# Start of the kernel: spreading c over the partitions through TensorE, a split first modulation row, and modulation semaphores merged

A Trainium2 kernel in raw Bass, reviewed for correctness before it was run.

## The reference

~~~python
import math
import jax, jax.numpy as jnp
from jax import lax
import numpy as np
D_MODEL = 2048
BATCH = 1
SEQ = 512
DEPTH = 1
GRID_W = 64
HEAD_DIM = 128
MIX_WIDTH = D_MODEL
NA_WIDTH = MIX_WIDTH // 2
DA_WIDTH = MIX_WIDTH - NA_WIDTH
NA_HEADS = NA_WIDTH // HEAD_DIM
DA_HEADS = DA_WIDTH // HEAD_DIM
DA_QK_DIM = HEAD_DIM // 2
NA_WIN_ROWS_MAX = 8
NA_WIN_COLS = 16
T5_BUCKETS = 32
T5_MAX_DIST = 128
D_FF = -(-8 * D_MODEL // (3 * 256)) * 256
Q_BLOCK = 128
EPS = 1e-6
PROJ_WIDTH = 3 * NA_WIDTH + 2 * DA_HEADS * 2 * DA_QK_DIM + DA_WIDTH
kernel_name = "hybrid_na_diffattn_adaln_block"
def rms_norm(x, g):
    xf = x.astype(jnp.float32)
    y = xf * lax.rsqrt(jnp.mean(xf * xf, axis=-1, keepdims=True) + EPS)
    return (y * g.astype(jnp.float32)).astype(x.dtype)
def neighbourhood_attention(q, k, v, rpb):
    B, S, H, dh = q.shape
    rows = S // GRID_W
    kr = min(NA_WIN_ROWS_MAX, rows)
    kc = NA_WIN_COLS
    qg = q.reshape(B, rows, GRID_W, H, dh)
    kg = k.reshape(B, rows, GRID_W, H, dh)
    vg = v.reshape(B, rows, GRID_W, H, dh)
    r = jnp.arange(rows)
    row_start = jnp.clip(r - kr // 2, 0, rows - kr)
    key_rows = row_start[:, None] + jnp.arange(kr)[None, :]
    k_band = kg[:, key_rows]
    v_band = vg[:, key_rows]
    cidx = jnp.arange(GRID_W)
    col_start = jnp.clip(cidx - kc // 2, 0, GRID_W - kc)
    in_win = (cidx[None, :] >= col_start[:, None]) & (cidx[None, :] < col_start[:, None] + kc)
    rel_r = key_rows - r[:, None] + NA_WIN_ROWS_MAX - 1
    rel_c = jnp.clip(cidx[None, :] - cidx[:, None], -(kc - 1), kc - 1) + NA_WIN_COLS - 1
    bias = rpb.astype(jnp.float32)[:, rel_r[:, None, :, None], rel_c[None, :, None, :]]
    s = jnp.einsum('brqhd,brjkhd->bhrqjk', qg, k_band).astype(jnp.float32) * (dh ** -0.5)
    s = s + bias[None]
    s = jnp.where(in_win[:, None, :], s, -jnp.inf)
    p = jax.nn.softmax(s.reshape(B, H, rows, GRID_W, kr * GRID_W), axis=-1)
    p = p.reshape(B, H, rows, GRID_W, kr, GRID_W).astype(v.dtype)
    o = jnp.einsum('bhrqjk,brjkhd->brqhd', p, v_band)
    return o.reshape(B, S, H * dh)
def t5_bucket(rel):
    nb = T5_BUCKETS // 2
    ret = jnp.where(rel > 0, nb, 0)
    n = jnp.abs(rel)
    max_exact = nb // 2
    nf = jnp.maximum(n, 1).astype(jnp.float32)
    large = max_exact + (jnp.log(nf / max_exact) / math.log(T5_MAX_DIST / max_exact)
                         * (nb - max_exact)).astype(jnp.int32)
    large = jnp.minimum(large, nb - 1)
    return ret + jnp.where(n < max_exact, n, large)
def differential_attention(q, k, v, t5_table, lam):
    B, S, H, _, dq = q.shape
    nblk = S // Q_BLOCK
    kpos = jnp.arange(S)
    q_blocks = jnp.moveaxis(q.reshape(B, nblk, Q_BLOCK, H, 2, dq), 1, 0)
    starts = jnp.arange(nblk) * Q_BLOCK
    table = t5_table.astype(jnp.float32)
    scale = dq ** -0.5
    def block_fn(args):
        qb, start = args
        qpos = start + jnp.arange(Q_BLOCK)
        bias = jnp.transpose(table[t5_bucket(kpos[None, :] - qpos[:, None])], (2, 0, 1))
        s = jnp.einsum('bqhmd,bkhmd->bhmqk', qb, k).astype(jnp.float32) * scale
        s = s + bias[None, :, None]
        p = jax.nn.softmax(s, axis=-1)
        a = (p[:, :, 0] - lam * p[:, :, 1]).astype(v.dtype)
        return jnp.einsum('bhqk,bkhd->bqhd', a, v)
    o = lax.map(block_fn, (q_blocks, starts))
    return jnp.moveaxis(o, 0, 1).reshape(B, S, H, v.shape[-1])
def setup_inputs(seed: int = 0) -> dict:
    key = jax.random.key(seed)
    ks = jax.random.split(key, 20)
    f32 = jnp.float32
    D = D_MODEL
    nrm = lambda k, shape, s: jax.random.normal(k, shape, f32) * s
    return {
        "x": nrm(ks[0], (BATCH, SEQ, D), 1.0),
        "c": nrm(ks[1], (BATCH, D), 1.0),
        "w_ada": nrm(ks[2], (DEPTH, D, 6 * D), 0.5 * D ** -0.5),
        "b_ada": nrm(ks[3], (DEPTH, 6 * D), 0.01),
        "norm1_g": 1.0 + nrm(ks[4], (DEPTH, D), 0.02),
        "w_in": nrm(ks[5], (DEPTH, D, PROJ_WIDTH), D ** -0.5),
        "na_rpb": nrm(ks[6], (DEPTH, NA_HEADS, 2 * NA_WIN_ROWS_MAX - 1, 2 * NA_WIN_COLS - 1), 0.5),
        "na_out_g": 1.0 + nrm(ks[7], (DEPTH, NA_WIDTH), 0.02),
        "da_lambda": nrm(ks[8], (DEPTH, 4, DA_QK_DIM), 0.1),
        "da_subln_g": 1.0 + nrm(ks[9], (DEPTH, HEAD_DIM), 0.02),
        "t5_table": nrm(ks[10], (T5_BUCKETS, DA_HEADS), 0.5),
        "w_out": nrm(ks[11], (DEPTH, MIX_WIDTH, D), MIX_WIDTH ** -0.5),
        "norm2_g": 1.0 + nrm(ks[12], (DEPTH, D), 0.02),
        "w_gate": nrm(ks[13], (DEPTH, D, D_FF), D ** -0.5),
        "w_up": nrm(ks[14], (DEPTH, D, D_FF), D ** -0.5),
        "w_down": nrm(ks[15], (DEPTH, D_FF, D), D_FF ** -0.5),
        "final_g": 1.0 + nrm(ks[16], (D,), 0.02),
    }
def reference(x, c, w_ada, b_ada, norm1_g, w_in, na_rpb, na_out_g, da_lambda, da_subln_g,
              t5_table, w_out, norm2_g, w_gate, w_up, w_down, final_g):
    B, S, D = x.shape
    cs = jax.nn.silu(c)
    o1 = NA_WIDTH
    o2 = o1 + NA_WIDTH
    o3 = o2 + NA_WIDTH
    o4 = o3 + DA_HEADS * 2 * DA_QK_DIM
    o5 = o4 + DA_HEADS * 2 * DA_QK_DIM
    for layer in range(DEPTH):
        mod = cs @ w_ada[layer] + b_ada[layer]
        sh1, sc1, g1, sh2, sc2, g2 = jnp.split(mod, 6, axis=-1)
        h = rms_norm(x, norm1_g[layer]) * (1 + sc1[:, None]) + sh1[:, None]
        proj = h @ w_in[layer]
        na_q = proj[..., :o1].reshape(B, S, NA_HEADS, HEAD_DIM)
        na_k = proj[..., o1:o2].reshape(B, S, NA_HEADS, HEAD_DIM)
        na_v = proj[..., o2:o3].reshape(B, S, NA_HEADS, HEAD_DIM)
        da_q = proj[..., o3:o4].reshape(B, S, DA_HEADS, 2, DA_QK_DIM)
        da_k = proj[..., o4:o5].reshape(B, S, DA_HEADS, 2, DA_QK_DIM)
        da_v = proj[..., o5:].reshape(B, S, DA_HEADS, HEAD_DIM)
        na_o = rms_norm(neighbourhood_attention(na_q, na_k, na_v, na_rpb[layer]), na_out_g[layer])
        lam_init = 0.8 - 0.6 * math.exp(-0.3 * layer)
        lp = da_lambda[layer].astype(jnp.float32)
        lam = jnp.exp(jnp.sum(lp[0] * lp[1])) - jnp.exp(jnp.sum(lp[2] * lp[3])) + lam_init
        da_o = differential_attention(da_q, da_k, da_v, t5_table, lam)
        da_o = (rms_norm(da_o, da_subln_g[layer]) * (1.0 - lam_init)).reshape(B, S, DA_WIDTH)
        mix = jnp.concatenate([na_o, da_o], axis=-1) @ w_out[layer]
        x = x + g1[:, None] * mix
        h2 = rms_norm(x, norm2_g[layer]) * (1 + sc2[:, None]) + sh2[:, None]
        ff = (jax.nn.silu(h2 @ w_gate[layer]) * (h2 @ w_up[layer])) @ w_down[layer]
        x = x + g2[:, None] * ff
    return rms_norm(x, final_g)
_drawn_inputs = setup_inputs
def setup_inputs(seed=0):
    import zlib
    import numpy as np
    out = dict(_drawn_inputs(seed))
    spreads = {}
    factors = {'b_ada': 3.978,
     'norm1_g': 8.0,
     'na_out_g': 8.0,
     'da_lambda': 5.745,
     'da_subln_g': 8.0,
     't5_table': 2.825,
     'norm2_g': 8.0,
     'final_g': 2.906}
    for name, (base, spread) in spreads.items():
        noise = np.random.default_rng([zlib.crc32(name.encode()), seed]).standard_normal(out[name].shape)
        drawn = base * np.exp(spread * noise) if base else spread * noise
        out[name] = __import__('jax').numpy.asarray(drawn.astype(out[name].dtype))
    for name, factor in factors.items():
        out[name] = (out[name] * factor).astype(out[name].dtype)
    return out
~~~

## The kernel before

This version passed the check below.

Parts that the change does not touch are left out, as marked.

~~~python
import math
from contextlib import ExitStack
import numpy as np
import concourse.bass as bass
from concourse import mybir
from concourse.alu_op_type import AluOpType as ALU
F32 = mybir.dt.float32
F32R = mybir.dt.float32r
ACT = mybir.ActivationFunctionType
AX = mybir.AxisListType
P = 128
D = 2048
S = 512
KT = D // P
QB = S // P
NH = 16
NAH = 8
GW = 64
WIN = 16
RR, RC = 15, 31
GR = S // GW
TC = GW // QB
SUB = 8
SW = SUB * GR
NSUB = GW // SUB
NA_FROM = (5, 3, 1, 0)
NA_WIDTH = (3, 4, 4, 3)
NA_SKIP = (0, 0, 0, SW)
FF = 5632
FT = FF // P
CH = 4
FC = FT // CH
HALF = KT // 2
PW = HALF * P
PH = 7
HS = S // 2
NPL = 4
FS = FT - NPL
NF = 7
PLAIN0 = (0, FT - 2 * PH)
ST0 = 2 * PH
UPDATES = 3
EPS = 1e-6
LAM_INIT = 0.8 - 0.6 * math.exp(-0.3 * 0)
BIG = 1e30
LAG = 1
BW = 2 * (NAH - 1) * GW
RAW_A, RAW_B = 6, 4
FIRST = 2
KA, KB = 8, 7
ROWS = (2, 1, 1, 1, 2, 1, 2, 1, 2, 1, 1, 1, 0, 0)
OUT_AFTER = {1: (0, 1, 2), 2: (3, 4, 5), 3: (6, 7, 8), 5: (9,), 7: (10,), 9: (11,), 11: (12,), 13: (13,)}
NORM_AFTER = {10: (0,), 12: (1, 2), 13: (3,)}
WARM = 10
NK = KA + KB
# ... lines 56 to 58 left out
AO = 8
ADA = {"na4": (6, -6), "da4": (4, 48 - 4 * (NAH + 1))}
ADA_O = 72
MIX_POOL = 8
# ... lines 63 to 65 left out
SHIFT = 4 * HALF
SD0 = DOWN0 + SHIFT
PD2 = SD0 + NF * HALF
PCOLS = PH * P
ORDER = ((0, 0), (0, 1), (1, 0), (1, 1))
BY_HALF = ((1, 0), (1, 1), (0, 0), (0, 1))
BY_TILE = ((0, 0), (1, 0), (0, 1), (1, 1))
RAW_OF = {(0, 0): 0, (0, 1): 2, (1, 0): 3, (1, 1): 1}
GRP0 = NH + KT // 2
PAD = 64
SPLIT_NO = {"A11": 0, "A22": 2, "S3": 3, "S2": 4, "S1": 5, "A12": 6, "S4": 8}
FORM_SLOT = {"A11": 0, "A22": 1, "S2": 0, "S3": 3, "S1": 4, "A12": 1, "S4": 3}
FIRST_SLOT = {"A11": 0, "A22": 4, "A12": 3, "S3": 1, "S2": 0, "S1": 4, "S4": 4}
FIRST_NO = {"A22": -1, "A12": 0, "A11": 3, "S3": 4, "S2": 5, "S1": 6, "S4": 8}
FORM_RAW = {"A11": 0, "A22": 3, "S2": 3, "S3": 0, "S1": 2, "A12": 1, "S4": 1}
# ... lines 81 to 85 left out
def layer(nc, x, c, w_ada, b_ada, norm1_g, w_first, w_in, rpb, na_g, lam_p, sub_g, t5, w_out, norm2_g, w_gu, w_down,
          final_g, out):
    ctx = ExitStack()
    with ctx:
        def sb(name, cols, dt=F32, parts=P):
            return ctx.enter_context(nc.sbuf_tensor(name, [parts, cols], dt))
        def sem(name):
            return ctx.enter_context(nc.semaphore(name))
        def bank(name):
            return ctx.enter_context(nc.psum_tensor(name, [P, S], F32))
        h_at = (nc.sbuf_base + 31) // 32 * 32
        H = sb("H", 2 * KT * S, F32R)
        H_hi, H_lo = H[:, 0:KT * S], H[:, KT * S:2 * KT * S]
        x_at = (nc.sbuf_base + 31) // 32 * 32
        X = sb("X", KT * S)
# ... lines 101 to 127 left out
        LINE = 128
# ... lines 129 to 135 left out
        TW = HALF * HS
# ... lines 137 to 154 left out
        PT = [[split_att[:, S * (2 * i + w):S * (2 * i + w + 1)] for w in range(2)] for i in range(2)]
# ... lines 156 to 159 left out
        bias = att[:, 14 * S:14 * S + BW]
        na_rows = bias[:, 0:4 * SW].rearrange("p (r e) -> p r e", r=GR)
        na_mid, na_left, na_right = [bias[:, at * SW:(at + n) * SW] for at, n in ((4, 4), (8, 3), (11, 3))]
        PN_hi, PN_lo = split_att[:, 0:2 * S], split_att[:, 2 * S:4 * S]
        first = [att[:, 1024 * s:1024 * s + 1024] for s in range(8)]
        mod_rows = [att[:, 2048 * s:2048 * s + 2048] for s in range(4)]
        sq_pair = [sq[:, 0:2 * S], adar[:, 0:2 * S]]
        sq_total = gf[:, 0:2 * S]
        key_stage = [a[:, S * n:S * n + S] for a, some in ((adar, 4), (sq, 2), (gf, 2)) for n in range(some)]
        key_land = raw[:, RAW_B * PW:RAW_B * PW + S]
        rpb_d = nc.dram_tensor("rpb_d", [2 * PAD + NAH * RR * RC], F32, kind="Internal")
        t5_d = nc.dram_tensor("t5_d", [NAH, 1024], F32, kind="Internal")
        f_d = nc.dram_tensor("f_d", [FT, P, S], F32, kind="Internal")
        keys_d = nc.dram_tensor("keys_d", [NK, P, S], F32, kind="Internal")
        PS = ctx.enter_context(nc.psum_tensor("PS", [P, 2 * S], F32))
        Pb = [bank("P0"), PS[:, 0:S]]
        Sb = [PS[:, S:2 * S], bank("S1")]
        Tb = [bank("T0"), bank("T1")]
        Ob = bank("O")
# ... lines 179 to 182 left out
        used = sem("used")
        ada_in = [sem("ada_in0"), sem("ada_in1")]
        first_in = [sem(f"first_in{i}") for i in range(8)]
        first_dot, ada_dot, kept = sem("first_dot"), sem("ada_dot"), sem("kept")
        mod_in = [sem(f"mod_in{i}") for i in range(4)]
        keys_in = [sem(f"keys_in{i}") for i in range(4)]
        key_out, key_in = sem("key_out"), sem("key_in")
        key_stored = [sem(f"key_stored{i}") for i in range(8)]
        mod_dot, s1_made, xn_made = sem("mod_dot"), sem("s1_made"), sem("xn_made")
        b1_ready, sq_folded = sem("b1_ready"), sem("sq_folded")
        bank_made, raw_kept, x_scaled, x_first = sem("bank_made"), sem("raw_kept"), sem("x_scaled"), sem("x_first")
        shift_ready, shift_hi, h_shifted = sem("shift_ready"), sem("shift_hi"), sem("h_shifted")
        c_in, x_in, par_in, xb_in = sem("c_in"), [sem(f"x_in{i}") for i in range(8)], sem("par_in"), \
            [sem(f"xb_in{i}") for i in range(4)]
        tab_in, tab_ready, tab_out = sem("tab_in"), sem("tab_ready"), sem("tab_out")
        const_ready, id_ready = sem("const_ready"), sem("id_ready")
        cs_ready = sem("cs_ready")
        sq_made, sq_summed = sem("sq_made"), sem("sq_summed")
        mod_ready, h_hi, h_ready = sem("mod_ready"), sem("h_hi"), sem("h_ready")
        lam_dot, lam_exp, lam_ready = sem("lam_dot"), sem("lam_exp"), sem("lam_ready")
        log_made, root_made = sem("log_made"), sem("root_made")
# ... lines 204 to 256 left out
        LAND = {"T2": T2, "T3": T3, "T4": T4, "H": (H_hi, H_lo, H_f), "T1": T1}
        IN_H = (("H", 4), ("H", 5), ("H", 6), ("H", 7))
        EARLY = (("T4", 0), ("T4", 1), ("T4", 2), ("T4", 3), ("T2", 0), ("T2", 1), ("T2", 2), ("T2", 3)) + IN_H\
            + (("T3", 0), ("T3", 1))
        LATE = tuple(("H", k) for k in (8, 9, 10, 11, 12, 13, 14, 0, 4, 5, 6, 7, 1, 2))
        LAST = (("T2", 0), ("T2", 1), ("T2", 2), ("T2", 3), ("T3", 0), ("T3", 1), ("T3", 2), ("T3", 3)) + IN_H\
            + (("T1", 0), ("T1", 1))
        HOMES = {"early": EARLY, "late": LATE, "last": LAST}
        ENDING = [(i, h, b) for h in (1, 0) for i in (HALF - 2, HALF - 1) for b in range(2)]
        def ending_no(n):
            return SD0 - 7 + n + 2 * (n >= 6)
        MOVED = tuple(j for j in range(2 * PH) if EARLY[j] != LATE[j])
# ... lines 269 to 271 left out
        RUNS = [("early", 0, 4), ("early", 4, 8), ("early", 8, 12), ("early", 12, 14),
# ... lines 273 to 313 left out
        T_DONE = 6 * HALF
        DONE = KT - 2
        BATCHES = (((0, 7), (7, DONE), (DONE, KT)), ((DONE, KT), (0, 5), (5, 10), (10, DONE)))
# ... lines 317 to 332 left out
        KEY_SLOTS = (0, 1, 4, 5)
        LATE_SLOTS = (2, 3, 0, 1)
# ... lines 335 to 345 left out
        PAIR_SRC = (0, 2, 1, 3)
        PAIR_MIX = [(0, 0), (0, 1), (1, 0), (1, 1)] + PAIR1[4:]
# ... lines 348 to 380 left out
        def _(sp):
# ... lines 382 to 392 left out
            def load_key(p):
                sp.dma_start(key_land, keys_d.ap()[bass.ds(p, 1)].rearrange("a p n -> (a p) n")).then_inc(key_in, 16)
            def load_ada(half, u):
                sp.dma_start(adar[:, half * 1024:half * 1024 + 1024],
                             w_ada[bass.ds(64 + u, 1)].rearrange("a p n -> (a p) n")).then_inc(ada_in[half], 16)
            def load_mod(i):
                if i >= 4:
                    sp.wait_ge(mod_dot, i - 3)
                row = 2 * KT * (1 - i // KT) + 2 * (i % KT)
                sp.dma_start(mod_rows[i % 4].rearrange("p (j c) -> p j c", j=2),
                             w_ada[row:row + 2].rearrange("j p c -> p j c")).then_inc(mod_in[i % 4], 16)
            def load_keys(k):
                if k >= 4:
# ... lines 406 to 411 left out
                sp.dma_start(blocks(raw[:, r0 + 2 * P:r0 + KA * P]), rows[:, :, 2 + k // HALF, c0:c0 + P])\
                    .then_inc(keys_in[k % 4], 16)
            def load_late(i):
                slot = LATE_SLOTS[i % 4]
                if i in (2, 3):
                    sp.wait_ge(lo_done, KT - 4 + i - 1)
                elif i >= 4:
                    sp.wait_ge(lo_done, KT + i - 3)
                load(slot, w_in[6 * (KA - FIRST + i // 2) + 2 + i % 2], PW)
            sp.dma_start(csb[:, D // 2:D], c.rearrange("a d -> (a d)")[D // 2:D].partition_broadcast(P)).then_inc(c_in, 16)
            load_mod(0)
            sp.dma_start(X[:, 0:S], x[:, 0:S]).then_inc(x_first, 16)
            load_keys(0)
            sp.dma_start(X[:, S:2 * S], x[:, S:2 * S]).then_inc(x_in[0], 16)
            for k in range(1, KT):
                load_mod(k)
                load_keys(k)
                g = (k + 1) // 2
                if k % 2 and g < KT // 2:
# ... lines 431 to 445 left out
            def load_na_bias(a):
                for r in range(GR):
                    src = bass.AP(rpb_d, PAD + r * RC - SUB, [[RR * RC, NAH], [1, TC], [RC, GR], [1, 4 * SUB]])
                    sp.dma_start(na_rows[r:P:GR], src[bass.ds(a, 1)].rearrange("a p r e -> (a p) r e"))\
                        .then_inc(na_in, 16)
            sp.wait_ge(mod_dot, 2 * KT)
            load_na_bias(0)
            def next_head(p, each, v, loads):
# ... lines 454 to 628 left out
        def _(pe):
# ... lines 630 to 748 left out
            def head_sum(a):
                pe.wait_ge(o_sq, a - (NAH - 1))
                pe.matmul(Mb[:, :], ones[:, :], sq[:, 0:S], start=True, stop=True).then_inc(o_sum, 1)
            def head_sum_parts(a):
                pe.wait_ge(const_ready, 4)
                pe.wait_ge(o_low, a - (NAH - 1))
                pe.matmul(Mb[:, :], ones_r[:, :], sq_parts[:, 0:S], start=True, stop=False)
                pe.matmul(Mb[:, :], ones_r[:, :], sq_parts[:, S:2 * S], start=False, stop=True).then_inc(o_sum, 1)
            def all_sum(n_added):
                pe.wait_ge(sq_added, n_added)
                pe.matmul(Mb[:, :], ones[:, :], sqacc[:, :], start=True, stop=True).then_inc(stat_made, 1)
            def head_piece(p, w, each, between=()):
                piece(piece_no(p, w, each), w % 2, Pb[(w // 2) % 2], H_hi, H_lo, half_kts(w % 2), KT - 1, between)
            def token_sum(n):
                pe.wait_ge(last_added, n)
                pe.matmul(Mb[:, :], ones[:, :], sqacc[:, :], start=True, stop=True).then_inc(stat_made, 1)
            def at_mid(f, *args):
                return {HALF // 2: lambda: f(*args)}
# ... lines 767 to 774 left out
            def da_step4(p, a, prev, na_sum=False):
# ... lines 776 to 779 left out
                pe.wait_ge(v_out, p)
                head_piece(p, 2, 4, {6: lambda: (pe.wait_ge(v_ready, a + 1), all_sum(NAH)) if na_sum else None})
                pe.wait_ge(q_out, p + 1)
                head_piece(p, 3, 4, {0: lambda: turn_probs(a, 0), 1: lambda: turn_probs(a, 1),
# ... lines 784 to 798 left out
                turn_probs(a, 0)
                head_piece(p, 3, 6, at_mid(turn_probs, a, 1))
                weigh(a, 0)
                turn_probs(a, 2)
                pe.wait_ge(q_out, p + 1)
                head_piece(p, 4, 6, {HALF // 2: lambda: (weigh(a, 1), turn_probs(a, 3))})
                weigh(a, 2)
                weigh(a, 3)
                head_piece(p, 5, 6, {2: lambda: (scores(p, "da", 0), scores(p, "da", 1)), 4: lambda: head_sum(a)})
            pe.wait_ge(const_ready, 2)
            pe.wait_ge(cs_ready, 1)
            for i in range(WARM):
                pe.matmul(key_banks[0][:, 0:P], ones[:, :], ones[:, :], start=True, stop=True)
            for k in range(KT):
                pe.wait_ge(lo_done, k + 1)
                pe.wait_ge(h_ready, k + 1)
                for b in range(KA):
                    mm = tile(key_banks[b], w_parts(k % 2), b, H_hi, H_lo, k, k == 0, k == KT - 1)
                    if k == KT - 1 and b < 2:
                        mm.then_inc(bank_made, 1)
                mm.then_inc(used, 1)
            pe.wait_ge(sq_folded, KT // 2)
            pe.wait_ge(raw_kept, 1)
            pe.matmul(Pb[0][:, :], ones[:, :], rstd[:, :], start=True, stop=True).then_inc(sq_summed, 1)
            for j in range(KB):
                if j == 0:
# ... lines 825 to 832 left out
            for h in range(2):
                head_piece(0, h, 4, {j: lambda k=k: pe.wait_ge(h_shifted, k + 1) for j, k in enumerate(half_kts(h))})
            pe.wait_ge(key_out, NK)
            head_piece(0, 2, 4)
# ... lines 837 to 877 left out
            T1c, T2c, T3c, T4c = [column(t, 0, 0, HS) for t in (T1, T2, T3, T4)]
            def form(f, a, bank, rhs, start=True, reopen=False, low_first=False, shift=0, first=False, ready=None):
                wh, wl = form_parts((FIRST_SLOT if first else FORM_SLOT)[a])
                made = SD0 + FIRST_NO[a] if first else split_no(f, a, shift)
# ... lines 882 to 916 left out
            with pe.Fori(NPL + 1, FT) as f:
                product_set(f)
            def down_pair(c, i, banks, banks_free, where, order=ORDER, f_wait=None):
                for q, (h, b) in enumerate(order):
                    opens, closes = (h, b) not in order[2:], (h, b) in order[2:]
# ... lines 922 to 936 left out
            OM = (Ob, Mb)
# ... lines 938 to 1019 left out
        def _(act):
# ... lines 1021 to 1161 left out
                exp(p, "da", 1)
                for k in range(3, 6):
                    mix_high(k)
                take_out(p, 5, 6, (vT, Pb[0][:, :]), v_out, 1.0)
                o_rooted(a)
                for k in range(6, HALF):
                    mix_high(k)
            def mix_high(k):
                act.activation(H_hi[:, k * S:k * S + S], X[:, k * S:k * S + S], ACT.Copy).then_inc(mix_hi, 1)
            c_row = c.rearrange("a d -> (a d)")
            act.dma_start(csb[:, 0:D // 2], c_row[0:D // 2].partition_broadcast(P)).then_inc(c_in, 16)
            for dst, src in ((bT, b_ada), (gn1, norm1_g)):
                act.dma_start(dst[:, :], src).then_inc(par_in, 16)
            def load_small():
                for dst, src in ((gsub, sub_g), (gn2, norm2_g), (gfin, final_g), (gna, na_g)):
                    act.dma_start(dst[:, :], src).then_inc(par_in, 16)
                act.dma_start(lams[:, :], lam_p.partition_broadcast(P)).then_inc(par_in, 16)
            def x_landed(k):
                if k < 2:
                    act.wait_ge((x_first, x_in[0])[k], 16)
# ... lines 1182 to 1184 left out
                act.wait_ge(s1_made, k + 1)
                act.activation(H_hi[:, k * S:k * S + S], X[:, k * S:k * S + S], ACT.Identity, scale=s1[:, k:k + 1])\
                    .then_inc(h_hi, 1)
            def square(k):
                g = k // 2
                if g >= 2:
                    act.wait_ge(sq_folded, max(1, g - 2))
                act.activation(sq_pair[g % 2][:, (k % 2) * S:(k % 2) * S + S], X[:, k * S:k * S + S], ACT.Square).then_inc(sq_made, 1)
            act.preload_act_table_set("silu_and_others")
            act.wait_ge(c_in, 32)
            act.activation(csb[:, :], csb[:, :], ACT.Silu).then_inc(cs_ready, 1)
            act.preload_act_table_set("natural_log_exp_and_others")
            act.wait_ge(const_ready, 3)
            for k in range(KT):
                act.wait_ge(keys_in[k % 4], 32 * (k // 4 + 1))
                if k >= 2:
                    act.wait_ge(used, k - 1)
                r0 = KEY_SLOTS[k % 4] * PW
                act.activation(w_parts(k % 2)[0], raw[:, r0:r0 + PW], ACT.Copy).then_inc(hi_done, 1)
                x_landed(k)
# ... lines 1205 to 1210 left out
            def keep_raw(e):
                act.wait_ge(bank_made, e + 1)
                act.wait_ge(sq_folded, KT // 2 - 1)
                act.activation(*key_views("na", key_stage[e], key_banks[e][:, :]), ACT.Copy).then_inc(raw_kept, 1)
            def scale_x(k):
                xk = X[:, k * S:k * S + S]
                act.activation(xk, xk, ACT.Identity, scale=s1[:, k:k + 1]).then_inc(x_scaled, 1)
            def shift_high(k):
                act.wait_ge(xn_made, k // 4 + 1)
                act.activation(H_hi[:, k * S:k * S + S], X[:, k * S:k * S + S], ACT.Identity, bias=mod[:, k:k + 1])\
                    .then_inc(shift_hi, 1)
            keep_raw(0)
            keep_raw(1)
            split_late(0)
            x_root()
            act.wait_ge(h_ready, KT)
            for i in range(1, 2 * KB):
                split_late(i)
                for k in range(2 * i - 2, min(2 * i, KT)):
                    scale_x(k)
            act.wait_ge(lam_dot, 2)
            act.activation(lexp[:, :], ldot[:, :], ACT.Exp).then_inc(lam_exp, 1)
            split_head(0, 0, 4)
            act.wait_ge(shift_ready, 1)
            for k in range(HALF):
                shift_high(k)
            split_head(0, 1, 4)
            for k in range(HALF, KT):
                shift_high(k)
            split_head(0, 2, 4)
            split_head(0, 3, 4)
            take_q(0, 4, "na")
            take_key(0)
# ... lines 1244 to 1254 left out
            last = NH - 1
            def split_out(i, j, slot=None, slot_free=2):
                if j == 4:
                    i, j = i + 1, 0
# ... lines 1259 to 1306 left out
            act.wait_ge(used, MLP0 + 3)
            act.activation(gate, Pb[0][:, :], ACT.Silu).then_inc(gated, 1)
            for f in range(1, NPL):
                for j in range(1, 4):
# ... lines 1311 to 1314 left out
                act.wait_ge(f_made, f)
                act.activation(gate, Pb[0][:, :], ACT.Silu).then_inc(gated, 1)
                if f < NPL - 1:
                    split_gu(f + 1, 0)
# ... lines 1319 to 1330 left out
            def silu(f):
                act.wait_ge(c11_made, nth(f))
                act.wait_ge(c12_made, 2 * f - (2 * NPL - 2))
                act.activation(gate, gate, ACT.Silu).then_inc(silu_made, 1)
            def product_set(f, first=False, last=False):
                split_form(f, "S3", summed, 4 * f + (1 - 4 * NPL), form_no(f, 0))
# ... lines 1337 to 1485 left out
        def _(dve):
# ... lines 1487 to 1493 left out
            def dot(wt, acc, count_sem):
                half = acc % 2
                dve.tensor_tensor_reduce(wt, wt, csb[:, half * 1024:half * 1024 + 1024], 1.0, 0.0, ALU.mult, ALU.add,
                                         st[:, acc:acc + 1]).then_inc(count_sem, 1)
            def ada(p, form, v):
                u, _ = ada_of(p, form)
# ... lines 1500 to 1527 left out
            def normalise(a, kind, q):
                t0 = score_no(a, kind)
                if kind == "na":
# ... lines 1531 to 1534 left out
                    e = na_scores(q)
                    dve.tensor_scalar(e, e, rr[:, q:q + 1], None, ALU.mult).then_inc(probs, 1)
                    return
                dve.wait_ge(exped, t0 + (2 * q + 2))
# ... lines 1539 to 1561 left out
            def q_low(a, bank, kind):
# ... lines 1563 to 1565 left out
                else:
                    lo, q, hi = blocks(q_lo[:, :]), backwards(bank[:, :]), blocks(q_hi.bitcast(F32))
                dve.scalar_tensor_tensor(lo, q, -q_scale(kind), hi, ALU.mult, ALU.subtract).then_inc(q_out, 1)
            def k_low(a, src):
                dve.wait_ge(k_high, a + 1)
                dve.tensor_tensor(k_lo[:, :], src, k_hi.bitcast(F32), ALU.subtract).then_inc(k_out, 1)
            def take_o(a, kind):
# ... lines 1573 to 1579 left out
                dve.scalar_tensor_tensor(dst, backwards(Ob[:, :]), gsub[:, 0:1], backwards(rstd[:, :]), ALU.mult, ALU.mult)\
                    .then_inc(o_out, 1)
            def token_rstd(n, between=None):
                dve.wait_ge(sq_added, NAH + (n - 2) * (KT - 1))
                dve.wait_ge(last_sq, n - 2)
# ... lines 1585 to 1590 left out
            def keep(p, form):
                u, each = ada_of(p, form)
                dve.wait_ge(ada_dot, u + each)
                dve.tensor_copy(modp[:, bass.ds(u + 64, each)], st[:, 0:each]).then_inc(kept, 1)
            def na_step4(p, a, pkind, begin=False):
                if begin:
# ... lines 1597 to 1683 left out
            def na_scale(ks):
                for k in ks:
                    xk = X[:, k * S:k * S + S]
                    dve.scalar_tensor_tensor(xk, xk, gna[:, k:k + 1], sqacc[:, :], ALU.mult, ALU.mult)\
                        .then_inc(na_scaled, 1)
            def add_mod(lo, hi, done):
                halves = modp[:, 2 * lo:2 * hi].rearrange("p (n h) -> p n h", h=2)
                dve.tensor_tensor(mod[:, lo:hi], halves[:, :, 0], halves[:, :, 1], ALU.add).then_inc(mod_ready, 1)
                dve.wait_ge(mod_ready, done + 1)
                dve.tensor_tensor(mod[:, lo:hi], mod[:, lo:hi], bT[:, lo:hi], ALU.add).then_inc(mod_ready, 1)
                dve.wait_ge(mod_ready, done + 2)
            dve.memset(ones[:, :], 1.0).then_inc(const_ready, 1)
            dve.memset(nmax[:, :], 0.0).then_inc(const_ready, 1)
            dve.memset(eps[:, :], EPS).then_inc(const_ready, 1)
            dve.wait_ge(par_in, 16 * 2)
            dve.tensor_scalar(mod[:, KT:2 * KT], bT[:, KT:2 * KT], 1.0, None, ALU.add).then_inc(b1_ready, 1)
            dve.wait_ge(b1_ready, 1)
            dve.wait_ge(cs_ready, 1)
            def mod_row(i):
                dve.wait_ge(mod_in[i % 4], 16 * (i // 4 + 1))
                col = KT + i if i < KT else i - KT
                dve.tensor_tensor_reduce(mod_rows[i % 4], mod_rows[i % 4], csb[:, :], 1.0, 0.0, ALU.mult, ALU.add,
                                         modp[:, col:col + 1]).then_inc(mod_dot, 1)
            def scale_column(k):
                dve.wait_ge(mod_dot, k + 1)
                dve.tensor_scalar(s1[:, k:k + 1], modp[:, KT + k:KT + k + 1], mod[:, KT + k:KT + k + 1], gn1[:, k:k + 1],
                                  ALU.add, ALU.mult).then_inc(s1_made, 1)
            def h_low(k):
                dve.wait_ge(h_hi, k + 1)
                dve.scalar_tensor_tensor(H_lo[:, k * S:k * S + S], X[:, k * S:k * S + S], s1[:, k:k + 1],
                                         H_hi[:, k * S:k * S + S].bitcast(F32), ALU.mult, ALU.subtract).then_inc(h_ready, 1)
            def add_squares(g):
                dve.wait_ge(sq_made, 2 * g + 2)
                if g == 1:
                    dve.tensor_tensor(sq_total, sq_pair[0], sq_pair[1], ALU.add).then_inc(sq_folded, 1)
                else:
                    dve.wait_ge(sq_folded, g - 1)
                    dve.tensor_tensor(sq_total, sq_total, sq_pair[g % 2], ALU.add).then_inc(sq_folded, 1)
            def split_keys(k):
                dve.wait_ge(hi_done, k + 1)
                hi, lo = w_parts(k % 2)
                r0 = KEY_SLOTS[k % 4] * PW
                dve.tensor_tensor(lo, raw[:, r0:r0 + PW], hi.bitcast(F32), ALU.subtract).then_inc(lo_done, 1)
            mod_row(0)
            scale_column(0)
            for k in range(KT):
                split_keys(k)
                h_low(k)
                if k + 1 < KT:
                    mod_row(k + 1)
                    scale_column(k + 1)
                if k % 2 and k > 1:
                    add_squares(k // 2)
            dve.wait_ge(sq_folded, KT // 2 - 1)
            dve.tensor_tensor(rstd[:, :], sq_total[:, 0:S], sq_total[:, S:2 * S], ALU.add).then_inc(sq_folded, 1)
            def take_early_key(e):
                if e < 2:
# ... lines 1741 to 1750 left out
                else:
                    to, by, key = stage_e, rstd[:, :], late_bank(e - KA)[:, :]
                dve.tensor_tensor(to, key, by, ALU.mult).then_inc(key_out, 1)
            def normalise_x(g):
                dve.wait_ge(x_scaled, 4 * g + 4)
                xs = X[:, 4 * g * S:4 * (g + 1) * S].rearrange("p (t n) -> p t n", n=S)
                dve.tensor_tensor(xs, xs, rstd[:, :].unsqueeze(1).broadcast_to([P, 4, S]), ALU.mult).then_inc(xn_made, 1)
            def split_late(i):
                split(KT + i, i % 2, LATE_SLOTS[i % 4])
            def shift_low(k):
                dve.wait_ge(shift_hi, k + 1)
                dve.scalar_tensor_tensor(H_lo[:, k * S:k * S + S], X[:, k * S:k * S + S], mod[:, k:k + 1],
                                         H_hi[:, k * S:k * S + S].bitcast(F32), ALU.add, ALU.subtract)\
                    .then_inc(h_shifted, 1)
            for i in range(2 * KB):
                split_late(i)
                for r in range(ROWS[i]):
                    mod_row(KT + sum(ROWS[:i]) + r)
                for e in OUT_AFTER.get(i, ()):
                    take_early_key(e)
                for g in NORM_AFTER.get(i, ()):
                    normalise_x(g)
            dve.wait_ge(mod_dot, 2 * KT)
            dve.tensor_tensor(mod[:, 0:KT], modp[:, 0:KT], bT[:, 0:KT], ALU.add).then_inc(shift_ready, 1)
            dve.wait_ge(shift_ready, 1)
            dve.wait_ge(const_ready, 3)
            dve.tensor_copy(ones_r[:, :], ones[:, :]).then_inc(const_ready, 1)
            dve.wait_ge(par_in, 16 * 7)
            for m in range(2):
                dve.tensor_tensor_reduce(lams[:, 128 * m:128 * m + 64], lams[:, 128 * m:128 * m + 64], lams[:, 128 * m + 64:128 * m + 128],
                                         1.0, 0.0, ALU.mult, ALU.add, ldot[:, m:m + 1]).then_inc(lam_dot, 1)
            dve.tensor_scalar(gsub[:, :], gsub[:, :], 1.0 - LAM_INIT, None, ALU.mult).then_inc(kept, 1)
            dve.memset(na_edge(0)[:, SW:2 * SW], 0.0).then_inc(edge_zero, 1)
            dve.memset(na_edge(3)[:, 0:SW], 0.0).then_inc(edge_zero, 1)
# ... lines 1785 to 1828 left out
            mix_low(10)
            split(WO0 + 3, 2, 3)
            mix_low(11)
            turned_low(last, 2)
            mix_low(12)
            turned_low(last, 3)
            mix_low(13)
            mix_low(14)
            dve.wait_ge(kept, heads_kept)
            add_mod(2 * KT, 3 * KT, 0)
            split(WO0 + 4, 0, 0)
            take_o(last, "da")
            mix_low(KT - 1)
            def update_x(m, bank, g0, n_used):
                dve.wait_ge(used, n_used)
                xm = X[:, bass.ds(m * S, S)]
                dve.scalar_tensor_tensor(xm, bank[:, :], mod[:, bass.ds(m + g0, 1)], xm, ALU.mult, ALU.add)\
                    .then_inc(x_new, 1)
            dve.wait_ge(xb_in[0], 16)
            update_x(0, Pb[1], 2 * KT, WO0 + 3)
            update_x(1, Pb[0], 2 * KT, WO0 + 4)
            def out_pair(i):
# ... lines 1851 to 1883 left out
                dve.wait_ge(first_dot, AO * i)
                dve.tensor_copy(modp[:, bass.ds(AO * i + (64 + ADA_O - AO), AO)], st[:, 0:AO]).then_inc(kept, 1)
                if final:
                    split(MLP0 + 1, 2, 1)
                update_x(2 * i + 1, Tb[1], 2 * KT, n + 4)
            out_pair(1)
            with dve.Fori(2, KT // 2 - 1) as i:
                out_pair(i)
            out_pair(KT // 2 - 1)
            def modulation():
                dve.wait_ge(kept, heads_kept + KT // 2 - 1)
                add_mod(3 * KT, 6 * KT, 2)
                dve.scalar_tensor_tensor(s2[:, :], mod[:, 4 * KT:5 * KT], 1.0, gn2[:, :], ALU.add, ALU.mult)\
                    .then_inc(mod_ready, 1)
                split(MLP0 + 2, 1, 2)
                dve.wait_ge(mod_ready, 5)
            token_rstd(3, modulation)
            def scaled(k):
                if k >= 4:
                    dve.wait_ge(mlp_ready, k - 3)
                dve.scalar_tensor_tensor(E0[k % 4], X[:, k * S:k * S + S], s2[:, k:k + 1], rstd[:, :],
                                         ALU.mult, ALU.mult).then_inc(t_made, 1)
            def h2_low(k):
                dve.wait_ge(h2_hi, k + 1)
                dve.scalar_tensor_tensor(H_lo[:, k * S:k * S + S], E0[k % 4], mod[:, 3 * KT + k:3 * KT + k + 1],
# ... lines 1909 to 1920 left out
            def make_t(u):
# ... lines 1922 to 1927 left out
                dve.wait_ge(t_step, s0 + 1)
                dve.tensor_tensor(T1[2][:, half], b11, b12, ALU.subtract).then_inc(t_step, 1)
                dve.wait_ge(t_step, s0 + 2)
                dve.tensor_tensor(T3[2][:, half], b22, b12, ALU.subtract).then_inc(t_step, 1)
                dve.wait_ge(t_step, s0 + 3)
                dve.tensor_tensor(T2[2][:, half], b22, T1[2][:, half], ALU.add).then_inc(t_step, 1)
                dve.wait_ge(t_step, s0 + 5)
                dve.tensor_tensor(T4[2][:, half], T2[2][:, half], b21, ALU.subtract).then_inc(t_step, 1)
            def t_low(u):
                half = slice(u * HS, u * HS + HS)
                for i, (hi, lo, full) in enumerate((T1, T3, T2, T4)):
                    dve.wait_ge(t_hi, 4 * u + i + 1)
                    dve.tensor_tensor(lo[:, half], full[:, half], hi[:, half].bitcast(F32), ALU.subtract).then_inc(t_lo, 1)
            def split_form(f, a, shift=0, first=False):
                dve.wait_ge(hi_done, SD0 + FIRST_NO[a] if first else split_no(f, a, shift))
# ... lines 1943 to 1960 left out
            dve.wait_ge(used, MLP0 + 4)
            dve.tensor_tensor(ftile, gate, Pb[1][:, :], ALU.mult).then_inc(f_made, 1)
            for f in range(1, NPL):
                for j in range(1, 4):
# ... lines 1965 to 1978 left out
                dve.wait_ge(f_stored, 16 * f)
                dve.tensor_tensor(ftile, gate, Pb[1][:, :], ALU.mult).then_inc(f_made, 1)
            def halves(ap):
                return ap.rearrange("p (w c) -> p w c", w=2)
# ... lines 1983 to 2015 left out
            def f_product(f):
                dve.wait_ge(silu_made, nth(f))
                dve.wait_ge(c2_made, 2 * f - (2 * NPL - 2))
                dve.tensor_tensor(ftile, ftile, gate, ALU.mult).then_inc(f_made, 1)
            def product_set(f, first=False, last=False):
                split_form(f, "S3")
# ... lines 2022 to 2071 left out
            def make_t_down(u):
                e, s0, half = stage(u), T_DONE + 4 * u, slice(u * HS, u * HS + HS)
                b11, b12, b21, b22 = [e[:, n * HS:n * HS + HS] for n in range(4)]
                dve.wait_ge(e_in[u % 2], 16 * (u // 2 + 1))
                dve.tensor_tensor(T1[2][:, half], b11, b12, ALU.subtract).then_inc(t_step, 1)
                dve.tensor_tensor(T3[2][:, half], b22, b12, ALU.subtract).then_inc(t_step, 1)
                dve.wait_ge(t_step, s0 + 1)
                dve.tensor_tensor(T2[2][:, half], b22, T1[2][:, half], ALU.add).then_inc(t_step, 1)
                dve.wait_ge(t_step, s0 + 3)
                dve.tensor_tensor(T4[2][:, half], T2[2][:, half], b21, ALU.subtract).then_inc(t_step, 1)
            def t_low_down(u):
                half = slice(u * HS, u * HS + HS)
                for i, (hi, lo, full) in enumerate((T1, T3, T2, T4)):
                    dve.wait_ge(t_hi, 4 * (HALF + u) + i + 1)
                    dve.tensor_tensor(lo[:, half], full[:, half], hi[:, half].bitcast(F32), ALU.subtract).then_inc(t_lo, 1)
            def split_ending(n):
                _, h, b = ENDING[n]
# ... lines 2089 to 2145 left out
            sum_2(FT)
            def x_part(f, b, half):
                return X[:, bass.ds(f * (2 * S) + (b * S + half * HS - 2 * FT * S), HS)]
            def add_x(xp, part, f, b):
# ... lines 2150 to 2282 left out
            def update_half(h, b):
                dve.wait_ge(used, down_no(1, HALF - 1, 2 * h + b) + 1)
                xh = token_half(DONE + b, h)[:, 0]
                dve.scalar_tensor_tensor(xh, half_cols((Tb, (Ob, Mb))[h][b], h), mod[:, 5 * KT + DONE + b:5 * KT + DONE + b + 1],
                                         xh, ALU.mult, ALU.add).then_inc(x_new, 1)
            def add_half(h, b):
                dve.wait_ge(last_sq, 2 * h + b + 2)
# ... lines 2290 to 2323 left out
        def _(pool):
# ... lines 2325 to 2334 left out
            pool.wait_ge(tab_in, 32)
            pool.tensor_scalar(rpb_rows, rpb_rows, -1.0, None, ALU.mult).then_inc(tab_ready, 1)
            pool.tensor_scalar(t5_cols, t5_cols, -1.0, None, ALU.mult).then_inc(tab_ready, 1)
            pool.wait_ge(tab_ready, 4)
            starts = bucket_starts()
            for t in range(16):
                lo, hi = starts[t], starts[t + 1]
                behind = small[0:NAH, S - hi:S - lo]
                pool.tensor_scalar(behind, behind, t5_cols[:, t:t + 1], None, ALU.add).then_inc(tab_ready, 1)
                if t:
                    ahead = small[0:NAH, S - 1 + lo:S - 1 + hi]
# ... lines 2346 to 2455 left out
def kernel(x, c, w_ada, b_ada, norm1_g, w_in, na_rpb, na_out_g, da_lambda, da_subln_g, t5_table, w_out, norm2_g,
# ... lines 2457 to 2486 left out
    for name, a in arrays.items():
        a = np.ascontiguousarray(a)
        ins["in_" + name] = a
        args.append(nc.dram_tensor("in_" + name, a.shape, mybir.dt.from_np(a.dtype), kind="ExternalInput").ap())
    args.append(nc.dram_tensor("out_0", (P, KT * S), F32, kind="ExternalOutput").ap())
# ... lines 2492 to 2496 left out
~~~

## The change

The conditioning vector c no longer reaches all 128 partitions by two broadcast DMAs. One small DMA puts it in partition 0 of a part of X that is not loaded yet. Four one-row matmuls against ones then spread it into four PSUM banks, and ScalarE applies Silu from there into csb. The first modulation row is computed in two halves so that VectorE can start once half of csb is ready. b1_ready and shift_ready are folded into mod_ready, which frees two semaphores for the new handshakes and moves the later mod_ready counts up by two.

~~~diff
--- before.py
+++ after.py
@@ -165,8 +165,9 @@
         mod_rows = [att[:, 2048 * s:2048 * s + 2048] for s in range(4)]
         sq_pair = [sq[:, 0:2 * S], adar[:, 0:2 * S]]
         sq_total = gf[:, 0:2 * S]
         key_stage = [a[:, S * n:S * n + S] for a, some in ((adar, 4), (sq, 2), (gf, 2)) for n in range(some)]
+        c_at = X[0:1, (KT - 4) * S:KT * S]
         key_land = raw[:, RAW_B * PW:RAW_B * PW + S]
         rpb_d = nc.dram_tensor("rpb_d", [2 * PAD + NAH * RR * RC], F32, kind="Internal")
         t5_d = nc.dram_tensor("t5_d", [NAH, 1024], F32, kind="Internal")
         f_d = nc.dram_tensor("f_d", [FT, P, S], F32, kind="Internal")
@@ -188,11 +189,11 @@
         keys_in = [sem(f"keys_in{i}") for i in range(4)]
         key_out, key_in = sem("key_out"), sem("key_in")
         key_stored = [sem(f"key_stored{i}") for i in range(8)]
         mod_dot, s1_made, xn_made = sem("mod_dot"), sem("s1_made"), sem("xn_made")
-        b1_ready, sq_folded = sem("b1_ready"), sem("sq_folded")
+        c_spread, row_part, sq_folded = sem("c_spread"), sem("row_part"), sem("sq_folded")
         bank_made, raw_kept, x_scaled, x_first = sem("bank_made"), sem("raw_kept"), sem("x_scaled"), sem("x_first")
-        shift_ready, shift_hi, h_shifted = sem("shift_ready"), sem("shift_hi"), sem("h_shifted")
+        shift_hi, h_shifted = sem("shift_hi"), sem("h_shifted")
         c_in, x_in, par_in, xb_in = sem("c_in"), [sem(f"x_in{i}") for i in range(8)], sem("par_in"), \
             [sem(f"xb_in{i}") for i in range(4)]
         tab_in, tab_ready, tab_out = sem("tab_in"), sem("tab_ready"), sem("tab_out")
         const_ready, id_ready = sem("const_ready"), sem("id_ready")
@@ -417,9 +418,8 @@
                     sp.wait_ge(lo_done, KT - 4 + i - 1)
                 elif i >= 4:
                     sp.wait_ge(lo_done, KT + i - 3)
                 load(slot, w_in[6 * (KA - FIRST + i // 2) + 2 + i % 2], PW)
-            sp.dma_start(csb[:, D // 2:D], c.rearrange("a d -> (a d)")[D // 2:D].partition_broadcast(P)).then_inc(c_in, 16)
             load_mod(0)
             sp.dma_start(X[:, 0:S], x[:, 0:S]).then_inc(x_first, 16)
             load_keys(0)
             sp.dma_start(X[:, S:2 * S], x[:, S:2 * S]).then_inc(x_in[0], 16)
@@ -804,10 +804,14 @@
                 head_piece(p, 4, 6, {HALF // 2: lambda: (weigh(a, 1), turn_probs(a, 3))})
                 weigh(a, 2)
                 weigh(a, 3)
                 head_piece(p, 5, 6, {2: lambda: (scores(p, "da", 0), scores(p, "da", 1)), 4: lambda: head_sum(a)})
-            pe.wait_ge(const_ready, 2)
-            pe.wait_ge(cs_ready, 1)
+            pe.wait_ge(const_ready, 1)
+            pe.wait_ge(c_in, 16)
+            for q in range(4):
+                pe.matmul(key_banks[q][:, :], ones[0:1, :], c_at[:, q * S:q * S + S], start=True, stop=True)\
+                    .then_inc(c_spread, 1)
+            pe.wait_ge(cs_ready, 4)
             for i in range(WARM):
                 pe.matmul(key_banks[0][:, 0:P], ones[:, :], ones[:, :], start=True, stop=True)
             for k in range(KT):
                 pe.wait_ge(lo_done, k + 1)
@@ -1167,10 +1171,9 @@
                 for k in range(6, HALF):
                     mix_high(k)
             def mix_high(k):
                 act.activation(H_hi[:, k * S:k * S + S], X[:, k * S:k * S + S], ACT.Copy).then_inc(mix_hi, 1)
-            c_row = c.rearrange("a d -> (a d)")
-            act.dma_start(csb[:, 0:D // 2], c_row[0:D // 2].partition_broadcast(P)).then_inc(c_in, 16)
+            act.dma_start(c_at, c).then_inc(c_in, 16)
             for dst, src in ((bT, b_ada), (gn1, norm1_g)):
                 act.dma_start(dst[:, :], src).then_inc(par_in, 16)
             def load_small():
                 for dst, src in ((gsub, sub_g), (gn2, norm2_g), (gfin, final_g), (gna, na_g)):
@@ -1190,10 +1193,11 @@
                 if g >= 2:
                     act.wait_ge(sq_folded, max(1, g - 2))
                 act.activation(sq_pair[g % 2][:, (k % 2) * S:(k % 2) * S + S], X[:, k * S:k * S + S], ACT.Square).then_inc(sq_made, 1)
             act.preload_act_table_set("silu_and_others")
-            act.wait_ge(c_in, 32)
-            act.activation(csb[:, :], csb[:, :], ACT.Silu).then_inc(cs_ready, 1)
+            for q in range(4):
+                act.wait_ge(c_spread, q + 1)
+                act.activation(csb[:, q * S:q * S + S], key_banks[q][:, :], ACT.Silu).then_inc(cs_ready, 1)
             act.preload_act_table_set("natural_log_exp_and_others")
             act.wait_ge(const_ready, 3)
             for k in range(KT):
                 act.wait_ge(keys_in[k % 4], 32 * (k // 4 + 1))
@@ -1230,9 +1234,9 @@
                     scale_x(k)
             act.wait_ge(lam_dot, 2)
             act.activation(lexp[:, :], ldot[:, :], ACT.Exp).then_inc(lam_exp, 1)
             split_head(0, 0, 4)
-            act.wait_ge(shift_ready, 1)
+            act.wait_ge(mod_ready, 2)
             for k in range(HALF):
                 shift_high(k)
             split_head(0, 1, 4)
             for k in range(HALF, KT):
@@ -1695,11 +1699,10 @@
             dve.memset(ones[:, :], 1.0).then_inc(const_ready, 1)
             dve.memset(nmax[:, :], 0.0).then_inc(const_ready, 1)
             dve.memset(eps[:, :], EPS).then_inc(const_ready, 1)
             dve.wait_ge(par_in, 16 * 2)
-            dve.tensor_scalar(mod[:, KT:2 * KT], bT[:, KT:2 * KT], 1.0, None, ALU.add).then_inc(b1_ready, 1)
-            dve.wait_ge(b1_ready, 1)
-            dve.wait_ge(cs_ready, 1)
+            dve.tensor_scalar(mod[:, KT:2 * KT], bT[:, KT:2 * KT], 1.0, None, ALU.add).then_inc(mod_ready, 1)
+            dve.wait_ge(mod_ready, 1)
             def mod_row(i):
                 dve.wait_ge(mod_in[i % 4], 16 * (i // 4 + 1))
                 col = KT + i if i < KT else i - KT
                 dve.tensor_tensor_reduce(mod_rows[i % 4], mod_rows[i % 4], csb[:, :], 1.0, 0.0, ALU.mult, ALU.add,
@@ -1723,9 +1726,16 @@
                 dve.wait_ge(hi_done, k + 1)
                 hi, lo = w_parts(k % 2)
                 r0 = KEY_SLOTS[k % 4] * PW
                 dve.tensor_tensor(lo, raw[:, r0:r0 + PW], hi.bitcast(F32), ALU.subtract).then_inc(lo_done, 1)
-            mod_row(0)
+            dve.wait_ge(mod_in[0], 16)
+            for half in range(2):
+                dve.wait_ge(cs_ready, 2 * half + 2)
+                w = mod_rows[0][:, half * 1024:half * 1024 + 1024]
+                dve.tensor_tensor_reduce(w, w, csb[:, half * 1024:half * 1024 + 1024], 1.0, 0.0, ALU.mult, ALU.add,
+                                         st[:, half:half + 1]).then_inc(row_part, 1)
+            dve.wait_ge(row_part, 2)
+            dve.tensor_tensor(modp[:, KT:KT + 1], st[:, 0:1], st[:, 1:2], ALU.add).then_inc(mod_dot, 1)
             scale_column(0)
             for k in range(KT):
                 split_keys(k)
                 h_low(k)
@@ -1770,10 +1780,10 @@
                     take_early_key(e)
                 for g in NORM_AFTER.get(i, ()):
                     normalise_x(g)
             dve.wait_ge(mod_dot, 2 * KT)
-            dve.tensor_tensor(mod[:, 0:KT], modp[:, 0:KT], bT[:, 0:KT], ALU.add).then_inc(shift_ready, 1)
-            dve.wait_ge(shift_ready, 1)
+            dve.tensor_tensor(mod[:, 0:KT], modp[:, 0:KT], bT[:, 0:KT], ALU.add).then_inc(mod_ready, 1)
+            dve.wait_ge(mod_ready, 2)
             dve.wait_ge(const_ready, 3)
             dve.tensor_copy(ones_r[:, :], ones[:, :]).then_inc(const_ready, 1)
             dve.wait_ge(par_in, 16 * 7)
             for m in range(2):
@@ -1834,9 +1844,9 @@
             turned_low(last, 3)
             mix_low(13)
             mix_low(14)
             dve.wait_ge(kept, heads_kept)
-            add_mod(2 * KT, 3 * KT, 0)
+            add_mod(2 * KT, 3 * KT, 2)
             split(WO0 + 4, 0, 0)
             take_o(last, "da")
             mix_low(KT - 1)
             def update_x(m, bank, g0, n_used):
@@ -1891,13 +1901,13 @@
                 out_pair(i)
             out_pair(KT // 2 - 1)
             def modulation():
                 dve.wait_ge(kept, heads_kept + KT // 2 - 1)
-                add_mod(3 * KT, 6 * KT, 2)
+                add_mod(3 * KT, 6 * KT, 4)
                 dve.scalar_tensor_tensor(s2[:, :], mod[:, 4 * KT:5 * KT], 1.0, gn2[:, :], ALU.add, ALU.mult)\
                     .then_inc(mod_ready, 1)
                 split(MLP0 + 2, 1, 2)
-                dve.wait_ge(mod_ready, 5)
+                dve.wait_ge(mod_ready, 7)
             token_rstd(3, modulation)
             def scaled(k):
                 if k >= 4:
                     dve.wait_ge(mlp_ready, k - 3)
~~~

## The check

The check is the build for the chip, then a run in the instruction-level simulator with its race detector on. The run must end, and the outputs must be finite and agree with the reference within bounds. The ways it can end:

A. it passes
B. a data race: two accesses to the same memory (SBUF, PSUM or DRAM) that nothing orders, a PSUM bank conflict among them
C. a semaphore race: a wait that different increments can meet, or an increment or clear that is not ordered with a wait and can change what the wait sees
D. deadlock or hang: instructions wait on each other for ever, whether the build finds the cycle, the simulator stops, or the run times out
E. NaN or inf turns up in an output or on the way
F. wrong values: finite, but they differ from the reference by more than the check allows
G. a read of memory that was never written or still holds another tile's data, or an access out of bounds
H. the build refuses the kernel: no space, an operand or instruction that the hardware rules do not allow, or a check of the builder such as low-precision accumulation
I. the chip stops the program with an error

## The review, before the run

**c_at in X, the riskiest reuse.** `c_at = X[0:1, (KT - 4) * S:KT * S]` covers tiles 12 to 15 of partition 0.
- The writer is `act.dma_start(c_at, c)`. PE reads it after `pe.wait_ge(c_in, 16)`, and this one DMA is now the only visible source of c_in.
- The x loads that overwrite it go out on SP inside the k loop. With `g = (k + 1) // 2`, tiles 12–13 load at k=11 and tiles 14–15 at k=13.
- Before that, `load_mod(11)` waits for mod_dot 8. Even mod_dot 1 needs cs_ready 4, hence c_spread 4, hence all four matmuls done. The overwrite is therefore ordered through PE, ACT, DVE and SP.
- The earlier x loads touch other columns.
- One doubt stays open: a Pool table such as `small` might lie in the tail of X at the start. Those definitions are not shown.

**PSUM banks.**
- `key_banks[q][:, :]` for q=0..3 is one 512-column fp32 bank each.
- ACT reads bank q after `act.wait_ge(c_spread, q + 1)`, while PE may be writing bank q+1. The banks differ, including the two halves of PS.
- PE next writes bank 0 in the WARM loop, and all eight banks at k=0. Both come after `pe.wait_ge(cs_ready, 4)`, so no write meets a Silu read.
- Each spread matmul has start and stop set, so no group is left open.

**Matmul shape.**
- lhsT is `ones[0:1, :]`, [1,128]; rhs is [1,512]; the output is [128,512].
- Both operands are F32 and start at partition 0. With K=1 only partition 0 is read, so no unwritten memory enters.
- A product with 1.0 and a single term leaves c as it was, to fp32 matmul precision.

**const_ready lowered from 2 to 1.** The visible increments all come from DVE, in order: ones, nmax, eps, then ones_r as the fourth. PE needs only ones here, so 1 suffices.

**csb.**
- ACT writes 512 columns per cs_ready increment.
- DVE reads columns 0–1023 after cs_ready 2 and 1024–2047 after 4.
- Later `mod_row` calls read all of csb, and DVE has by then passed 4.

**First row.**
- mod_rows[0] holds the two 1024-column halves in the order in which load_mod lays them, matching the csb halves.
- The partial sums go to st[:, 0:1] and st[:, 1:2]. `dve.wait_ge(row_part, 2)` guards the add into modp[:, KT:KT+1], the column that mod_row(0) wrote before.
- mod_dot still rises by one for this row, so `load_mod(4)`'s wait for 1 frees the slot only after both reductions.
- st's later dots are on the same engine, behind its waits for row_part 2 and, in `scale_column(0)`, for mod_dot 1.

**mod_ready counts.**
- 1 is b+1 and 2 is the shift; ACT and DVE wait for 2.
- `add_mod(2 * KT, 3 * KT, 2)` makes 3 and 4 and waits for each.
- `add_mod(3 * KT, 6 * KT, 4)` makes 5 and 6, s2 makes 7, and the wait is for 7.
- All shown increments are on DVE in program order, so no wait can be met by a foreign increment.
- A wait for an old mod_ready number in hidden code would now pass too early. The visible consumers are DVE itself, ACT with its wait for 2, and engines gated by t_made, which comes after the wait for 7.

**Deadlock.** DVE's first memset needs nothing. ACT issues c, bT and gn1 before any wait. PE needs ones and c, ACT needs PE, and DVE needs ACT and the first SP load. The chain has no cycle.

**Build.** Two semaphores go and two come. The reference c is (1, 2048), and the old code flattened it as "a d", so the plain DMA into [1, 2048] matches. The sliced tensor_tensor_reduce form already exists in `dot`.

**Numerics.** Only the summation order of row 0 changes.

The place that deserves the least trust is the borrowed tail of X, because the homes of the early Pool tables are not visible. Next comes any hidden wait on mod_ready.

A 0.87, B 0.05, C 0.02, D 0.01, E 0.005, F 0.015, G 0.01, H 0.015, I 0.005.

Forecast: A.

## The result

The version passed the check. It also gave the right result on a Trainium2 chip.

## Which parts matter

Each of these was run through the same check:

- the change without its part at lines 421 to 809 (from `sp.dma_start(csb[:, D // 2:D], c.rearrange("a d -> (a d)")[D // 2:D].p`) of the kernel before: deadlocked ("DeadlockException: Deadlock detected! / simulate(): machine quiescent with 57 timeline(s) still parked — deadlock: /   core 0 I-10410: parked on DeviceAcquire { device: Engine { engine: DVE, component: WAIT_STAGE }, role: OTHER, parts: DeviceParts { mask: 65535, mode: 0 } }")

## Why

The version passed with the race detector on, so none of the orderings below was reported broken in the run. The arguments come from the code as printed. Only the first is also tested by a run with a part left out.

**The spread handshake.** In PE order the four matmuls with `.then_inc(c_spread, 1)` come first, then `pe.wait_ge(cs_ready, 4)`, then the WARM loop. In ACT order `act.wait_ge(c_spread, q + 1)` precedes each Silu, which increments cs_ready. In DVE order `dve.wait_ge(cs_ready, 2 * half + 2)` precedes each half reduction. Each wait points to an engine that can already move, so there is no cycle.

The run without the part at lines 421 to 809 keeps the old PE code. That code has no spread matmuls, and its `pe.wait_ge(cs_ready, 1)` stands ahead of WARM. ACT's first c_spread wait then has no increment anywhere, cs_ready stays at 0, and PE and DVE wait for ACT. The run deadlocked, and its message shows a timeline parked on acquiring DVE's `WAIT_STAGE`. The message does not say which wait that was.

**c_at inside X.** `c_at = X[0:1, (KT - 4) * S:KT * S]` is columns of tiles 12 to 15.
- Each x load of the SP loop comes at an odd k, with `g = (k + 1) // 2`. If load g covers tiles 2g and 2g+1 (the line is left out), these tiles are loaded at k=11 and k=13.
- In SP order `load_mod(11)` comes first and waits for mod_dot 8.
- mod_dot 1 already needs row_part 2, which needs cs_ready 4, which needs all four matmuls to have finished reading c_at.

Placing c at the front of X would break this: `sp.dma_start(X[:, 0:S], x[:, 0:S])` is issued with no wait on PE (not run).

**PSUM banks.** ACT reads bank q only after matmul q has completed, while PE writes later banks. The Trainium skill's PSUM page says that two engines on one bank and quadrant at once collide. WARM writes `key_banks[0]`, and the cs_ready wait keeps it behind the Silu read. Without that wait, the two could meet on bank 0 (not run).

The count of 4 is stricter than bank 0 needs. The k=0 matmuls also wait for lo_done 1, which DVE gives only after its own cs_ready 4.

**First row.** The two reductions write st columns 0 and 1, and `dve.wait_ge(row_part, 2)` guards their sum. The Trainium skill's VectorE page says program order on that engine does not make a read after write safe, so this wait is needed. The sum raises mod_dot by exactly one. `scale_column(0)` and `load_mod(4)` therefore keep their counts.

**mod_ready.** The printed increments are all on DVE:

| Count | Producer |
|---|---|
| 1 | b plus one |
| 2 | the shift |
| 3, 4 | `add_mod(2 * KT, 3 * KT, 2)` |
| 5, 6 | `add_mod(3 * KT, 6 * KT, 4)` |
| 7 | s2 |

The waits follow these numbers. Had `add_mod` kept a base of 0, its inner waits for 1 and 2 would already be met, and its second add could read mod before the first had landed. A last wait left at 5 would already be met and would no longer hold the readers of s2 back (neither run).

**Not settled.** The printed code does not show what else uses the tail of X at the start, nor how key_banks is laid out. The pass speaks for both, but only for these inputs. The left-out run removed the SP broadcast's deletion and the PE part together, so it does not separate them. No timing is shown.

## On a chip

The version also gave the right result on a Trainium2 chip, so correctness there rests on that shown result and not on the simulator alone. Whether the new start is faster than the two broadcasts is open, since nothing shown times either version.

## The review in hindsight

The forecast was right. The deciding step was the chain for the borrowed memory: `load_mod(11)` waits for mod_dot 8, and "even mod_dot 1 needs cs_ready 4, hence c_spread 4, hence all four matmuls done". It closed the one printed place where a DMA on another queue could overwrite c under PE's read.

The second was the full count of mod_ready from 1 to 7, with each producer named. Some of those waits would have been met too early if one base had been missed.

The review's deadlock paragraph, "PE needs ones and c, ACT needs PE, and DVE needs ACT", is the dependence that the left-out run shows: without PE's part, and with SP's old broadcast put back, the machine stops.

One limit is real but small. The tile numbers for k=11 and k=13 were stated as fact, although the load line itself is left out, so they are an inference from g. The doubt over Pool tables in the tail of X was rightly kept open and given a small chance.

## What to carry to other kernels

When a value is parked in memory that a later load will fill, follow the loading engine's own waits back until they reach the last reader of the parked value. When several semaphores are merged into one, list every increment in order and renumber every wait, because a wait left at an old number can be met too early. A new handshake must arrive with both sides: in the run above, leaving out the producer's part, with the old SP broadcast put back, ended in deadlock.
